# A change to a kernel

A Trainium2 kernel in raw Bass. Each change is traced through the code before it is run; then its result is given, and at the end why.

## The inputs

From the reference program:

~~~python
D_MODEL = 2048
BATCH = 1
SEQ = 256
DEPTH = 1
PLE_DIM = 256
ATTN_HEADS = 16
ATTN_KV_HEADS = 4
ATTN_HEAD_DIM = 64
ATTN_GROUP = ATTN_HEADS // ATTN_KV_HEADS
ATTN_Q_WIDTH = ATTN_HEADS * ATTN_HEAD_DIM
ATTN_KV_WIDTH = ATTN_KV_HEADS * ATTN_HEAD_DIM
WINDOW = 128
ATTN_BLOCK = 128
ROPE_THETA = 10000.0
HGRN_WIDTH = D_MODEL // 2
HGRN_EXPAND = 128
HGRN_HEADS = HGRN_WIDTH // HGRN_EXPAND
HGRN_DK = HGRN_EXPAND
HGRN_DV = HGRN_WIDTH // HGRN_HEADS
HGRN_CHUNK = 64
D_FF = ((8 * D_MODEL + 3 * 256 - 1) // (3 * 256)) * 256
RMS_EPS = 1e-6
IN_SIZES = (ATTN_Q_WIDTH, ATTN_KV_WIDTH, ATTN_KV_WIDTH,
            HGRN_HEADS * HGRN_DK, HGRN_HEADS * HGRN_DK, HGRN_HEADS * HGRN_DV, HGRN_HEADS * HGRN_DV,
            D_MODEL, D_MODEL)
IN_WIDTH = sum(IN_SIZES)
DEPTH_2 = 2
D_FOURIER = D_MODEL // 2
FOURIER_GROUPS = 8
FOURIER_GROUP_DIM = D_FOURIER // FOURIER_GROUPS
V_HEAD_DIM = 128
D_ATTN = D_MODEL // 2
N_HEADS = D_ATTN // V_HEAD_DIM
QK_NOPE_DIM = 128
def setup_inputs(seed=0):
    out = dict(first_inputs(seed))
    for name, value in second_inputs(seed + 1).items():
        if name != "x":
            out[name + "_2"] = value
    return out
def setup_inputs(seed=0):
    import zlib
    import numpy as np
    out = dict(_drawn_inputs(seed))
    spreads = {}
    factors = {'attn_sinks': 3.077,
     'hgrn_gnorm': 3.795,
     'g_mix_post': 3.887,
     'g_ffn_pre': 3.934,
     'g_ffn_post': 5.387,
     'g_ple_pre': 8.0,
     'g_ple_post': 5.672,
     'b_ada_2': 8.0,
     'q_norm_2': 8.0,
     'w_q_b_2': 4.884,
     'kv_norm_2': 8.0}
    for name, (base, spread) in spreads.items():
        noise = np.random.default_rng([zlib.crc32(name.encode()), seed]).standard_normal(out[name].shape)
        drawn = base * np.exp(spread * noise) if base else spread * noise
        out[name] = __import__('jax').numpy.asarray(drawn.astype(out[name].dtype))
    for name, factor in factors.items():
        out[name] = (out[name] * factor).astype(out[name].dtype)
    return out
~~~

## The kernel

This version passes the check below. Parts that the changes do not touch are left out, as marked.

~~~python
from collections import deque
from contextlib import ExitStack
from dataclasses import dataclass
import numpy as np
import concourse.bass as bass
from concourse import mybir
# ... lines 7 to 12 stand in the diff
P = 128
D = 2048
DFF = 5632
EPS = 1e-6
MAGIC = 12582912.0
ALPHA = 4.0 ** 0.25
TWO_PI = 2.0 * np.pi
C1 = 6.28125
# ... lines 21 to 24 left out
FPARTS = ((0, 4), (4, 8), (8, 11))
# ... lines 26 to 33 left out
def constants():
# ... lines 35 to 42 left out
    for n, L in enumerate(LEVELS):
# ... lines 44 to 47 left out
    half = 32
# ... lines 49 to 64 left out
class Block:
# ... lines 66 to 74 left out
    split: int = 0
# ... lines 76 to 82 left out
def plan():
    b = []
    def add(name, n, w, row0, nk, n0, nw, ph, pair0=0, **k):
# ... lines 86 to 96 left out
    for n in range(4):
        add("wo", n, "w_out", 0, 16, 512 * n, 512, "H2", evict="dve", split=4 if n == 3 else 0)
    for z, (p0, p1) in enumerate(FPARTS):
# ... lines 100 to 107 left out
    for n in range(4):
        add("pgate", n, "w_ple_gate", 0, 16, 512 * n, 512, "Y3", whole="hwx" if n == 0 else "",
            split=8 if n == 3 else 0)
    for l in range(2):
# ... lines 112 to 126 left out
        for n in range(4):
            add(f"wo{l}", n, f"w_out_2@{l}", 0, 16, 512 * n, 512, z5, evict="dve", split=8 if n == 3 else 0)
    return b
BLK = plan()
INDEX = {(b.name, b.n): i for i, b in enumerate(BLK)}
SLOTS = []
UNITS = []
for _i, _b in enumerate(BLK):
# ... lines 135 to 137 left out
    _c = _nu - _b.split
    SLOTS += [(_i, u, (0, 1)) for u in range(_c)]
    if _b.split:
        SLOTS += [(_i, u, (0,)) for u in range(_c, _nu)]
        _b.half = len(SLOTS) - 1
# ... lines 143 to 145 left out
def blk(name, n=0):
    return BLK[INDEX[name, n]]
def slot(name, n=0, u=0):
    return blk(name, n).first + u
# ... lines 150 to 155 left out
LENT = [("Y", -1, None, last_unit("qkv", 2), "Y1"),
        ("H", slot("pgate", 1), last_unit("pproj", 3), last_unit("pgate", 3), "H50"),
        ("H", slot("wo0", 1), last_unit("za0", 1), last_unit("wo0", 3), "H51"),
        ("H", slot("wo1", 1), last_unit("za1", 1), last_unit("wo1", 3), "")]
def most(t):
    if t < 8:
        return t + 2 + max(0, t - 4) // 2
    for b in BLK:
        if b.name == "wo0" and b.split and b.half < t <= b.last:
            return b.g0 + b.nk // 2 + 1 + (t == b.last)
        if b.split and not b.turned and b.half < t <= b.last:
# ... lines 167 to 170 left out
    place, at = [], {}
# ... lines 172 to 183 left out
        at[t] = []
# ... lines 185 to 200 left out
def modulation_after():
    mixing = [i for i, b in enumerate(BLK) if (b.name == "gates" and b.n >= 6) or b.name in ("wa", "wh", "gate", "up", "down")
              or b.name == "wo"]
    order = [BLK[i].g0 + u for i in mixing for u in range(BLK[i].nk // 2)]
    edge = order.index(last_unit("wo", 3))
    ok = [g for j, g in enumerate(order) if j >= 4 and not edge - 4 < j <= edge + 14 and j < len(order) - 4]
    out, n = {}, 0
    for j, g in enumerate(ok):
        m = -(-256 * (j + 1) // len(ok))
        out[g] = list(range(n, m))
        n = m
    assert n == 256
    return out
MOD_AFTER = modulation_after()
# ... lines 215 to 221 stand in the diff
    mod: int
    place: object
    prev: object
    why: str
ITEMS, ITEM_OF, MOD_ITEM, ITEMS_AT, WINDOW_LAST = [], {}, {}, {}, {}
def items():
    old = {}
    ring, now = deque(), None
    for t in range(-1, NS):
        ITEMS_AT[t] = []
        for g in SPLIT_AT[t]:
            for m in [-1] + MOD_AFTER.get(g, []):
# ... lines 234 to 245 left out
                ITEMS.append(Item(g if m < 0 else -1, m, key, old.get((key, p[2])), p[2]))
                old[key, p[2]] = i
# ... lines 248 to 255 left out
class Sig:
    def __init__(self, sem):
        self.sem, self.n, self.count, self.sure = sem, 0, {}, False
    def up(self, *key, by=1):
        self.n += by
        if self.sure:
            assert self.count[key] == self.n, key
        else:
            assert key not in self.count, key
        self.count[key] = self.n
        return self.sem, by
    def dma(self, *key):
        return self.up(*key, by=16)
    def at(self, *key):
        return self.sem, self.count[key] if self.sure else 0
    def name(self, *key):
        self.count[key] = self.n
# ... lines 273 to 290 left out
    def wait_ge(self, sem, v):
        if self.seen.get(id(sem), 0) < v:
            self.i.wait_ge(sem, v)
            self.seen[id(sem)] = v
# ... lines 295 to 433 left out
def program(nc, A, out):
    es = ExitStack()
    with es:
# ... lines 437 to 448 left out
        HH = sb("hh", [P, 16, 256], F32R)
        HL = sb("hl", [P, 16, 256], F32R)
        AH = sb("ah", [P, 16, 256], F32R)
        AL = sb("al", [P, 16, 256], F32R)
        AR = sb("arena", [P, 88 * 256])
        BANK = [es.enter_context(nc.psum_tensor(f"bank{i}", [P, 512], F32)) for i in range(8)]
        S = Sigs(lambda name: es.enter_context(nc.semaphore(name)))
        OPND = {"H": (HH, HL), "Y": (AH, AL)}
        bank_of = {}
        def kb(off, size):
            return AR[:, off * 256:(off + size) * 256]
        def two(off, size):
            return kb(off, size).rearrange("p (m n) -> p m n", m=2)
        def raw_at(place):
            kind, i = place
            return RAW[:, i, :] if kind == "raw" else kb(i, 4)
        def landed(place):
            return S.get(f"d_{place[0]}{place[1]}")
        def split_at(g):
# ... lines 468 to 470 left out
            hi, lo = OPND[op]
            ks = slice(4 * i, 4 * i + 4)
            return hi[:, ks, :].rearrange("p k t -> p (k t)"), lo[:, ks, :].rearrange("p k t -> p (k t)")
# ... lines 474 to 494 left out
        WP, WT, GB2 = ST[:, 144:146], kb(8, 1)[0:2, 128:256], kb(10, 6)[0:2, :]
# ... lines 496 to 498 left out
        ZERO = kb(58, 1)
# ... lines 500 to 502 left out
        LB8, LB1 = kb(13, 1)[:, 0:16].rearrange("p (a c) -> p a c", a=2), kb(13, 1)[:, 16:24]
        RW = kb(14, 2)
        LBR = kb(32, 8).rearrange("p (a n) -> p a n", a=2)
        JUNK = kb(58, 2)
        AQT = kb(56, 8).rearrange("p (b s t) -> p b s t", b=2, s=4)
        AKT = kb(64, 2).rearrange("p (b t) -> p b t", b=2)
        AV, TA, TB, TC = two(66, 2), two(40, 4), two(44, 4), two(68, 4)
        TQ_ = [TA, two(48, 4)]
        TKV, ON = two(52, 4), two(48, 8)
        QT, KT, BT = (kb(o, 8).rearrange("p (b m h t) -> p b m h t", b=2, m=2, h=4) for o in (0, 8, 16))
        V, HG = two(24, 8), two(32, 8)
        GA = two(40, 16)
        GB = [two(o, 4) for o in (56, 60, 0, 4)]
# ... lines 516 to 521 stand in the diff
        WF_ = [kb(o, 4).rearrange("p (g n) -> p g n", g=8) for o in (56, 53)]
        AB = kb(80, 8).rearrange("p (m g n) -> p m g n", m=2, g=8)
        TX, TT2 = [two(0, 4), two(4, 4)], [kb(8, 2), kb(10, 2)]
        FY, FZ, CU = two(12, 8), two(29, 8), kb(37, 5)[:, 0:8 * 129].rearrange("p (g n) -> p g n", g=8)
        NB = kb(45, 1)[0:8, 0:129]
        QN = kb(29, 8).rearrange("p (h t) -> p h t", h=8)
        QR = kb(20, 4).rearrange("p (h t) -> p h t", h=4)
        KR = kb(24, 1)
        VN, ZT = two(54, 8), two(80, 4)
        TQ, TRK, TS = two(0, 4), two(4, 4), two(8, 4)
        KN = kb(45, 8).rearrange("p (h t) -> p h t", h=8)
        QV, QA, QB = two(0, 4), two(4, 4), two(8, 4)
        YA = two(37, 8)
        ONE, GBC, PART = kb(9, 1)[:, 0:128], kb(9, 1)[:, 128:160].rearrange("p (k c) -> p k c", k=2), kb(9, 1)[:, 160:166]
        JG, JZ, ZG3 = kb(9, 1)[:, 176:192], kb(60, 2), kb(62, 2)
        JA, JV, W3 = kb(8, 2), kb(10, 2), kb(12, 2)
        PB = [kb(o, 2).rearrange("p (h k) -> p h k", h=2) for o in (25, 27)]
        PT2 = [kb(84, 2), kb(62, 2)]
        GW, LG, LB = kb(0, 8), kb(32, 8), kb(40, 8)
        Z, DG = two(16, 16), kb(8, 1)[0:16, 0:128]
        xd = A["x"].rearrange("b (m p) d -> p (b m) d", p=P)
        od = out.rearrange("b (m p) d -> p (b m) d", p=P)
        def att_s(half):
            return kb(72 + 8 * half, 4).rearrange("p (h k) -> p h k", h=4)
        def att_p(half):
            return kb(76 + 8 * half, 4)
# ... lines 548 to 550 left out
        def hg_e(b):
            return kb(64 + 4 * b, 4)
        def hg_s(b):
            return kb(72 + 4 * b, 4).rearrange("p (m h t) -> p m h t", m=2, h=4)
        def hg_at(off, m_step, L, l_size):
            return bass.AP(tensor=AR[:, :].tensor, offset=off, ap=[[88 * 256, P], [m_step, 2], [2 * L, 256 // L], [1, l_size]])
        def hg_cut(k, L):
            o = 256 * k
            return hg_at(o, 512 + L, L, L), hg_at(o + L, 512 - L, L, L), hg_at(o + L - 1, 513, L, 1)
        def hg_x(b):
            return kb(80 + 2 * b, 2).rearrange("p (h t) -> p h t", h=4)
        def hg_stat(b, k):
            return ST[:, 56 + 16 * b + 8 * k:56 + 16 * b + 8 * k + 8]
# ... lines 564 to 569 stand in the diff
        BEFORE = {"H2": last_unit("gates", 7), "Y2": last_unit("wh", 3), "H30": last_unit("wo", 3),
                  "H31": last_unit("down", 3), "H32": last_unit("down", 7), "H4": last_unit("down", 7),
                  "Y3": last_unit("up", 10), "Y40": last_unit("pgate", 3), "Y41": last_unit("wo0", 3),
                  "Y50": last_unit("vb0", 1), "Y51": last_unit("vb1", 1)}
        def before(ph, p):
            if (ph, p // 2) in OP_LENT:
                return OP_LENT[ph, p // 2]
            return BEFORE[f"Y4{ph[2]}" if ph[:2] == "Y5" and p < 4 else ph] if ph != "H1" else None
        def drive(eng, main, stages):
            live = []
            for t in range(-1, NS + 40):
# ... lines 581 to 592 left out
                for g in list(live):
                    try:
                        next(g)
# ... lines 596 to 603 left out
        def sp(e):
            i = e.i
            def item(n):
# ... lines 607 to 610 left out
                elif it.why == "hgrn":
                    e.wait_ge(*S.p_op.at("Y1", 7))
                    e.wait_ge(*S.v_hgrn.at(1, "n", 1))
                elif it.why == "merged":
                    e.wait_ge(*S.p_op.at("H2", 7))
# ... lines 616 to 626 left out
                i.dma_start(dst, src).then_inc(*landed(it.place).dma(n))
            def x_t(p):
                a, b = 512 * p if p else -XC, 512 * p + 512
                i.dma_start(AR[:, 40 * 256 + a:40 * 256 + b], A["x_t"][:, XC + a:XC + b]).then_inc(*S.get(f"d_xt{p}").dma())
            def x_nat(c):
                cs = slice(512 * c, 512 * c + 512)
                i.dma_start(X0[:, :, cs], xd[:, :, cs]).then_inc(*S.get(f"d_x{c}").dma())
# ... lines 634 to 646 left out
            i.dma_start(CST[:, 0:K_IF], A["k_cst"]).then_inc(*S.d_cst.dma())
            i.dma_start(SINK, A["attn_sinks"].partition_broadcast(P).rearrange("p a n -> p (a n)")).then_inc(*S.d_sink.dma())
            i.dma_start(GN, A["hgrn_gnorm"].partition_broadcast(P).rearrange("p a n -> p (a n)")).then_inc(*S.d_gn.dma())
            for n in range(10, len(ITEMS)):
                item(n)
            for m in range(2):
                for n in (3, 0, 1, 2) if m else range(4):
                    e.wait_ge(*S.v_ln.at(1, m, n))
                    i.dma_start(od[:, m, n * 512:(n + 1) * 512], XR[:, m, n * 512:(n + 1) * 512]).then_inc(*S.d_out.dma(m, n))
            e.wait_ge(*S.d_out.at(1, 2))
        def pool(e):
            i = e.i
            e.wait_ge(*S.a_op.at("H1", 3))
            i.dma_start(CCOL[:, :], A["c_col"]).then_inc(*S.d_ccol.dma())
            i.dma_start(BCOL[:, :], A["b_col"]).then_inc(*S.d_bcol.dma())
            i.dma_start(LB8, A["hgrn_lb_logits"].rearrange("a (p c) -> p a c", c=8)).then_inc(*S.d_lb8.dma())
# ... lines 663 to 670 left out
            def lb():
# ... lines 672 to 674 left out
                i.dma_start(A["lb_row"].rearrange("a (p c) -> p a c", c=8), LB8).then_inc(*S.d_lbw.dma())
                e.wait_ge(*S.d_lbw.at())
                for a in range(2):
                    i.dma_start(LBR[:, a, :], A["lb_row"][a:a + 1, :].partition_broadcast(P)
                                .rearrange("p a n -> p (a n)")).then_inc(*S.d_lbr.dma(a))
# ... lines 680 to 687 left out
            def wa(n):
                yield
                cs = slice(n * 512, (n + 1) * 512)
                e.wait_ge(*S.p_op.at("Y1", 7))
                e.wait_ge(*S.p_hgrn.at(1, "o", 1))
                i.dma_start(XR[:, :, cs], xd[:, :, cs]).then_inc(*S.get(f"d_xr{n}").dma())
# ... lines 694 to 701 left out
            def wo_root(m):
                e.wait_ge(*S.v_rms.at("wo", m))
# ... lines 704 to 716 left out
            def pn():
                e.wait_ge(*S.p_unit.at(last_unit("wo", 3)))
                e.wait_ge(*S.v_res.at("Y2", 3))
                i.dma_start(PN, A["p_t"]).then_inc(*S.d_pn.dma())
                yield
            def prefetch(l):
                if l == 0:
                    e.wait_ge(*S.v_op.at("H4", 7))
                    e.wait_ge(*S.v_item.at(WINDOW_LAST["merged"]))
                    e.wait_ge(*S.a_sq.at("Y3", 3, 1))
                else:
                    e.wait_ge(*S.p_mla.at(0, 1, 3, "o"))
                    e.wait_ge(*S.p_mla.at(0, 0, 3, "o"))
                    e.wait_ge(*S.p_op.at("Y50", 7))
                i.dma_start(CS_[l], A["k_cs"].rearrange("(k p) n -> p k n", p=P)).then_inc(*S.d_mix.dma(l, 0))
                i.dma_start(CC_[l], A["k_cc"]).then_inc(*S.d_mix.dma(l, 1))
                i.dma_start(WF_[l], A["w_fmix_2"][l].rearrange("g c d -> c g d")).then_inc(*S.d_mix.dma(l, 2))
# ... lines 734 to 740 left out
            def fourier(l):
# ... lines 742 to 744 left out
                i.dma_start(CU[64:65, 0::2, :], NB[1::2, :]).then_inc(*S.d_ny.dma(l, 0))
                i.dma_start(CU[0:1, 1::2, :], NB[0::2, :]).then_inc(*S.d_ny.dma(l, 1))
# ... lines 747 to 757 left out
            def gate_row(l):
# ... lines 759 to 761 left out
                i.dma_start(A["g_row"][l].rearrange("(r c) -> r c", c=P), DG).then_inc(*S.d_grow.dma(l))
                e.wait_ge(*S.d_grow.at(l))
                i.dma_start(GW, A["g_row"][l:l + 1, :].partition_broadcast(P).rearrange("p a n -> p (a n)")).then_inc(*S.d_gw.dma(l))
            def ln_rows(l):
                e.wait_ge(*S.p_op.at(f"Y5{l}", 7))
                e.wait_ge(*S.p_mla.at(l, 1, 3, "o"))
                if l == 0:
                    for k, name in enumerate(("ln_g_2", "ln_b_2")):
                        i.dma_start(GBC[:, k, :], A[name][0:1, :].rearrange("a (p c) -> (a p) c", c=16)).then_inc(*S.d_gb.dma(k))
                for k, name in enumerate(("ln_g_2", "ln_b_2")):
                    i.dma_start(GB2[k:k + 1, :], A[name][l:l + 1, 0:1536]).then_inc(*S.d_gw2.dma(l, k))
# ... lines 773 to 786 left out
        def pe(e):
# ... lines 788 to 806 left out
            def t_pair(ph, p, nat):
                four(bank((ph, p), S.v_op, ph, p), nat).then_inc(*S.p_op.up(ph, p))
# ... lines 809 to 819 left out
            def unit(t):
# ... lines 821 to 824 left out
                if t == bl.first and b >= 2:
                    e.wait_ge(*(S.v_ev if BLK[b - 2].evict == "dve" else S.a_ev).at(b - 2))
                hi, lo = pair_of(bl.ph, bl.pair0 + u)
                wh, wl = split_at(g)
                op, first, last = (bl.ph, bl.pair0 + u), u == 0, u == bl.nk // 2 - 1
                if bl.whole and u == 0:
                    for z in bl.whole:
# ... lines 832 to 836 left out
                        else:
                            e.wait_ge(*S.v_op.at(*op))
                        for q in range(2):
                            if z == "h" and q:
                                e.wait_ge(*S.a_op.at(*op))
# ... lines 842 to 845 left out
                    x.then_inc(*S.p_unit.up(g))
                    return
                e.wait_ge(*S.v_item.at(ITEM_OF[g]))
                e.wait_ge(*S.v_op.at(*op))
                if bl.turned:
# ... lines 851 to 856 left out
                    if 1 in ms:
                        x.then_inc(*S.p_unit.up(g))
# ... lines 859 to 866 left out
                if 1 in ms:
                    x.then_inc(*S.p_unit.up(g))
# ... lines 869 to 881 left out
            def att(half):
                s, pt = att_s(half), att_p(half)
                for kvb in range(2):
                    e.wait_ge(*S.a_q.at(kvb, 1))
                    e.wait_ge(*S.a_k.at())
                    for n in range(2):
# ... lines 888 to 918 left out
                        for g in range(4):
                            for kt in range(nb):
                                for r in (0, 64):
                                    p0 = (g * nb + kt) * P + r
# ... lines 923 to 946 left out
            def hq(b):
                yield
                yield
                e.wait_ge(*S.a_ev.at(INDEX["hq", b]))
# ... lines 951 to 953 left out
            def hgrn(b):
                E, s, x = hg_e(b), hg_s(b), hg_x(b)
                for n, L in enumerate((128,) + LEVELS):
# ... lines 957 to 985 left out
                e.wait_ge(*S.a_ev.at(INDEX["hv", b]))
# ... lines 987 to 1014 left out
                        t = tr(bk[:, j * P:(j + 1) * P], ADA[l][:, (3 * h + j) * P:(3 * h + j + 1) * P])
                    t.then_inc(*S.p_mod.up(l, h))
                    yield
            def res_pair(ph, p):
                e.wait_ge(*S.v_res.at(ph, p // 2))
                t_pair(ph, p, XR[:, :, p * 256:(p + 1) * 256])
            def up(c):
# ... lines 1022 to 1027 stand in the diff
                    yield
            def mix(l):
                e.wait_ge(*S.d_mix.at(l, 2))
                for g in range(2):
                    bk = bank(("mix", l, g), S.a_mix, l, g)
                    mm(bk[:, :].rearrange("p (g n) -> p g n", g=4), CC_[l][:, g * P:(g + 1) * P], WF_[l][:, g::2, :],
                       True, True).then_inc(*S.p_mix.up(l, g))
            def h_pair(l, p):
                e.wait_ge(*S.a_norm.at(l, p // 2))
                e.wait_ge(*S.v_norm.at(l, p // 2))
                ph, nat = f"H5{l}", TX[p // 2 % 2][:, :, p % 2 * 256:(p % 2 + 1) * 256]
                t_pair(ph, p, nat)
            def h_turn(l, p):
                e.wait_ge(*S.a_norm.at(l, p // 2))
                e.wait_ge(*S.v_norm.at(l, p // 2))
                ph, nat = f"H5{l}", TX[p // 2 % 2][:, :, p % 2 * 256:(p % 2 + 1) * 256]
                for q, sig in enumerate((S.v_aff, S.a_aff)):
                    bk = bank((ph, p, q), sig, l, p)
                    for m in range(2):
                        t = tr(bk[:, m * P:(m + 1) * P], nat[:, m, q * P:(q + 1) * P])
                    t.then_inc(*(S.p_op.up(ph, p) if q else S.p_opa.up(ph, p)))
# ... lines 1049 to 1074 left out
            def cq(l):
                yield
                yield
                e.wait_ge(*S.a_ev.at(INDEX[f"cq{l}", 0]))
# ... lines 1079 to 1081 left out
            def ckv(l):
                yield from range(3)
                e.wait_ge(*S.a_ev.at(INDEX[f"ckv{l}", 0]))
# ... lines 1085 to 1113 left out
            def mla(l, z):
                pt = PT2[z]
                for j in range(4):
                    if z == 0:
                        e.wait_ge(*S.a_qr.at(l, j // 2))
                        e.wait_ge(*S.a_ev.at(INDEX[f"qn{l}", j // 2]))
                        e.wait_ge(*S.a_ev.at(INDEX[f"kn{l}", j // 2]))
# ... lines 1121 to 1148 left out
                    e.wait_ge(*S.a_ev.at(INDEX[f"vb{l}", j // 2]))
# ... lines 1150 to 1181 left out
        def act(e):
# ... lines 1183 to 1190 left out
            def copy(o, x, scale=1.0):
                return f(o, x, ACTF.Copy, scale=scale)
            def acc(b, m, n=512):
                return BANK[2 * (b % 2) + m][:, 0:n]
            def ended(name, n=0):
                e.wait_ge(*S.p_unit.at(last_unit(name, n)))
                return INDEX[name, n]
            def high(t):
                for n in ITEMS_AT[t]:
                    it = ITEMS[n]
                    if it.unit >= 0:
# ... lines 1202 to 1204 left out
                        if PLACE[g][1] is not None:
                            e.wait_ge(*S.p_unit.at(PLACE[g][1]))
                        copy(split_at(g)[0][:, 0:w], raw_at(it.place)[:, 0:w]).then_inc(*S.a_hi.up(g))
            def split(ph, p, scale=None):
                hi = pair_of(ph, p)[0]
                e.wait_ge(*S.p_op.at(ph, p))
                if before(ph, p) is not None:
                    e.wait_ge(*S.p_unit.at(before(ph, p)))
                ps = BANK[bank_of[ph, p]][:, :].rearrange("p (k t) -> p k t", k=2)
                if scale is None:
                    copy(hi, ps).then_inc(*S.a_op.up(ph, p))
                else:
                    x = copy(hi[:, 0, :], ps[:, 0, :], scale=scale[0])
                    if p == 0:
                        x.then_inc(*S.a_tile.up(ph))
                    copy(hi[:, 1, :], ps[:, 1, :], scale=scale[1]).then_inc(*S.a_op.up(ph, p))
            def begin():
                e.wait_ge(*S.v_zero.at())
                copy(ZERO[:, 129:130], ZERO[:, 128:129]).then_inc(*S.a_pre.up())
            def x_split(p):
                hi = pair_of("H1", p)[0]
# ... lines 1226 to 1229 left out
                copy(hi[:, 1, :], XT[:, 2 * p + 1, :], scale=XCOL[:, 2 * p + 1:2 * p + 2]).then_inc(*S.a_op.up("H1", p))
# ... lines 1231 to 1252 left out
            def q(b):
# ... lines 1254 to 1259 left out
                for s in range(2):
                    e.wait_ge(*S.p_q.at(b, s))
                    copy(AQT[:, b, 2 * s:2 * s + 2, :].rearrange("p s t -> p (s t)"), BANK[bank_of["q", b, s]][:, :]).then_inc(*S.a_q.up(b, s))
                    yield
            def kv():
# ... lines 1265 to 1272 left out
                copy(AKT.rearrange("p b t -> p (b t)"), BANK[bank_of["k"]][:, :]).then_inc(*S.a_k.up())
            def att(half):
                s, pt = att_s(half), att_p(half)
                for kvb in range(2):
                    for n in range(2):
# ... lines 1278 to 1297 left out
                        copy(pt[:, 0:512], BANK[bank_of["t", half, kvb, n, 0]][:, :]).then_inc(*S.a_att.up(half, kvb, n, "c", 0))
# ... lines 1299 to 1365 left out
            def hgrn(b):
                E, x = hg_e(b), hg_x(b)
                for n in range(8):
# ... lines 1369 to 1373 left out
                    if n == 0:
                        e.wait_ge(*S.p_hgrn.at(b, 0))
                        e.wait_ge(*S.p_att.at(1, 1, 1, "o"))
                        copy(x.rearrange("p h t -> p (h t)"), BANK[bank_of["hg", b, 0]][:, :]).then_inc(*S.a_hgrn.up(b, "x"))
# ... lines 1378 to 1382 left out
                for m in range(2):
                    e.wait_ge(*S.p_hgrn.at(b, "o", m))
                    copy(O[:, m, :], BANK[bank_of["hgo", b, m]][:, :]).then_inc(*S.a_hgrn.up(b, "o", m))
                    yield
                yield from range(5)
                for p in range(2):
                    split("Y1", 4 + 2 * b + p)
                    yield
            def gates(n):
                z = ended("gates", n)
                if n < 4:
                    e.wait_ge(*S.p_op.at("Y1", 3))
# ... lines 1395 to 1404 left out
            def wh(n):
# ... lines 1406 to 1408 left out
                for p in range(2 * n, 2 * n + 2):
                    split("H2", p)
# ... lines 1411 to 1417 left out
            def wo(n):
                z = ended("wo", n)
                e.wait_ge(*S.v_add.at(0))
                for m in range(2):
                    square(JUNK, acc(z, m), SS[:, m, n:n + 1], S.a_sq, "wo", n, m)
                yield
            def wo_half():
                z = INDEX["wo", 3]
                e.wait_ge(*S.p_half.at(z))
                square(JUNK, acc(z, 0), SS[:, 0, 3:4], S.a_sq, "wo", 3, 0)
                yield
            def wo_end():
                z = ended("wo", 3)
                square(JUNK, acc(z, 1), SS[:, 1, 3:4], S.a_sq, "wo", 3, 1)
            def res_pair(ph, p):
                c = COL["ffn" if ph == "Y2" else "ple"] + 2 * p
                split(ph, p, [COLS[:, c:c + 1], COLS[:, c + 1:c + 2]])
            def after(ph, _):
                for n in range(4):
                    e.wait_ge(*S.v_res.at(ph, n))
                    e.wait_ge(*S.v_rms.at(*(("wo", 1) if ph == "Y2" else (ph,))))
# ... lines 1439 to 1443 left out
            def gate(c):
                z = ended("gate", c)
                e.wait_ge(*S.v_r1.at("Y2"))
                if c > 1:
                    e.wait_ge(*S.v_ev.at(INDEX["up", c - 2]))
                for m in range(2):
                    x = f(G_[c % 2][:, m, :], acc(z, m), ACTF.Silu, scale=R1[:, m:m + 1])
                x.then_inc(*S.a_ev.up(z))
# ... lines 1452 to 1461 stand in the diff
                cs = slice(n * 512, (n + 1) * 512)
                if part == 0:
                    z = ended("down", n)
                    e.wait_ge(*S.v_res.at("Y2", 3))
                    for m in range(2):
                        x = copy(YR[:, m, cs], acc(z, m))
                    x.then_inc(*S.a_ev.up(z))
                elif part == 2:
                    e.wait_ge(*S.v_ev.at(INDEX["down", 8 + n]))
                    for m in range(2):
                        square(JUNK, YR[:, m, cs], SS[:, m, n:n + 1], S.a_sq, "down", n, m)
                yield
            def pn_t():
                e.wait_ge(*S.d_pn.at())
                e.wait_ge(*S.p_unit.at(before("H4", 7)))
                copy(pair_of("H4", 7)[0], PN).then_inc(*S.a_op.up("H4", 7))
                yield
            def pproj(n):
                z = ended("pproj", n)
                e.wait_ge(*S.v_item.at(WINDOW_LAST["merged"]))
                for m in range(2):
                    x = copy(E_[:, m, n * 512:(n + 1) * 512], acc(z, m))
# ... lines 1484 to 1502 left out
            def pg_a(m):
                z, G = INDEX["pgate", 3], G_[1][:, m, :]
# ... lines 1505 to 1527 left out
            def row_pair(l):
                e.wait_ge(*S.p_lw.at(l))
                copy(WT, BANK[bank_of["lw", l]][0:2, 0:P]).then_inc(*S.a_lw.up(l))
# ... lines 1531 to 1533 left out
            def mix(l):
                for g in range(2):
# ... lines 1536 to 1541 left out
                    copy(AB[:, 0, g::2, :], ps)
                    copy(AB[:, 1, g::2, :], ps, scale=CST[:, K_SG + g:K_SG + g + 1]).then_inc(*S.a_mix.up(l, g))
            def norm(l, n):
                if n == 0:
                    e.wait_ge(*S.v_pre.at(l, "nm"))
                if n > 1:
                    e.wait_ge(*S.p_op.at(f"H5{l}", 2 * n - 3))
# ... lines 1549 to 1553 left out
            def h_free(ph, p):
                if before(ph, p) is not None:
                    e.wait_ge(*S.p_unit.at(before(ph, p)))
            def h_pair(l, p):
                ph = f"H5{l}"
                hi, (scale, bias) = pair_of(ph, p)[0], h_columns(l, p)
                e.wait_ge(*S.p_op.at(ph, p))
# ... lines 1561 to 1566 left out
                f(hi[:, 1, :], ps[:, 1, :], ACTF.Identity, scale=scale[1], bias=bias[1]).then_inc(*S.a_op.up(ph, p))
            def h_affine(l, p):
                ph, T = f"H5{l}", TT2[p % 2].rearrange("p (k t) -> p k t", k=2)
                scale, bias = h_columns(l, p)
                e.wait_ge(*S.p_op.at(ph, p))
                e.wait_ge(*S.v_op.at(ph, p - 2))
                f(T[:, 1, :], BANK[bank_of[ph, p, 1]][:, 0:256], ACTF.Identity, scale=scale[1], bias=bias[1]).then_inc(*S.a_aff.up(l, p))
            def h_split(l, p):
# ... lines 1575 to 1578 left out
                copy(pair_of(ph, p)[0], T).then_inc(*S.a_op.up(ph, p))
# ... lines 1580 to 1585 left out
            def fourier(l):
# ... lines 1587 to 1589 left out
                copy(NB, BANK[bank_of["ny", l]][0:8, 0:129]).then_inc(*S.a_ny.up(l))
                for j in range(4):
# ... lines 1592 to 1594 left out
                    copy(CU[64:P, 2 * j:2 * j + 2, :], ps[64:P, ::-1, 0:129]).then_inc(*S.a_four.up(l, j))
                    yield
            def cq(l):
                z = ended(f"cq{l}")
                e.wait_ge(*S.p_op.at(f"H5{l}", 7))
# ... lines 1600 to 1609 left out
            def ckv(l):
# ... lines 1611 to 1628 left out
                copy(KR, BANK[bank_of["kr", l]][:, 0:256]).then_inc(*S.a_kr.up(l))
# ... lines 1630 to 1655 left out
            def qr(l):
                z = ended(f"qr{l}")
                e.wait_ge(*S.p_op.at(f"Y4{l}", 5))
# ... lines 1659 to 1662 left out
                for b in range(2):
                    e.wait_ge(*S.p_qr.at(l, b))
                    copy(QR[:, 2 * b:2 * b + 2, :].rearrange("p j t -> p (j t)"), BANK[bank_of["qr", l, b]][:, :]).then_inc(*S.a_qr.up(l, b))
# ... lines 1666 to 1692 left out
            def gate_row(l):
                e.wait_ge(*S.p_dg.at(l))
                e.wait_ge(*S.p_qr.at(l, 1))
                copy(DG, BANK[bank_of["dg", l]][0:16, 0:P]).then_inc(*S.a_dg.up(l))
                yield
            def wo2(l, n):
                e.wait_ge(*S.p_op.at(f"Y5{l}", 7))
# ... lines 1700 to 1730 left out
        def dve(e):
            i = e.i
            def tt(o, a, b, op):
                return i.tensor_tensor(o, a, b, op)
# ... lines 1735 to 1747 left out
            def ended(name, n=0):
                e.wait_ge(*S.p_unit.at(last_unit(name, n)))
# ... lines 1750 to 1753 left out
            def held(t):
                for n in ITEMS_AT[t]:
                    it = ITEMS[n]
                    raw = raw_at(it.place)
                    if it.unit >= 0:
# ... lines 1759 to 1762 left out
                        tt(wl[:, 0:w], raw[:, 0:w], wh[:, 0:w].bitcast(F32), ALU.subtract).then_inc(*S.v_item.up(n))
# ... lines 1764 to 1773 left out
            def split(ph, p, scale=None):
                hi, lo = pair_of(ph, p)
                e.wait_ge(*S.a_op.at(ph, p))
                ps = BANK[bank_of[ph, p]][:, :].rearrange("p (k t) -> p k t", k=2)
                if scale is None:
                    tt(lo, ps, hi.bitcast(F32), ALU.subtract).then_inc(*S.v_op.up(ph, p))
                else:
                    stt(lo[:, 0, :], ps[:, 0, :], scale[0], hi[:, 0, :].bitcast(F32), ALU.mult, ALU.subtract)
                    stt(lo[:, 1, :], ps[:, 1, :], scale[1], hi[:, 1, :].bitcast(F32), ALU.mult, ALU.subtract).then_inc(*S.v_op.up(ph, p))
# ... lines 1783 to 1785 left out
            def x_split(p):
                hi, lo = pair_of("H1", p)
                e.wait_ge(*S.a_op.at("H1", p))
                stt(lo[:, 0, :], XT[:, 2 * p, :], XCOL[:, 2 * p:2 * p + 1], hi[:, 0, :].bitcast(F32), ALU.mult, ALU.subtract)
                stt(lo[:, 1, :], XT[:, 2 * p + 1, :], XCOL[:, 2 * p + 1:2 * p + 2], hi[:, 1, :].bitcast(F32), ALU.mult,
                    ALU.subtract).then_inc(*S.v_op.up("H1", p))
# ... lines 1792 to 1837 left out
            def q(b):
                yield
                e.wait_ge(*S.a_ev.at(INDEX["qkv", b]))
# ... lines 1841 to 1849 left out
            def kv():
                yield
                e.wait_ge(*S.a_ev.at(INDEX["qkv", 2]))
# ... lines 1853 to 1908 left out
            def lb():
                e.wait_ge(*S.d_lb8.at())
                then(tt(LB1, LB8[:, 0, :], LB8[:, 1, :], ALU.max), S.v_lb, "max")
                tt(LB8, LB8, LB1.unsqueeze(1).to_broadcast([P, 2, 8]), ALU.subtract).then_inc(*S.v_lb.up("sub"))
# ... lines 1913 to 1918 left out
            def hf(b):
                cs = slice(b * 512, (b + 1) * 512)
                yield
                e.wait_ge(*S.a_ev.at(INDEX["hf", b]))
# ... lines 1923 to 1935 left out
            def hgrn(b):
# ... lines 1937 to 1995 left out
                e.wait_ge(*S.a_ev.at(INDEX["hg", b]))
# ... lines 1997 to 2006 left out
            def wa(n):
                z = ended("wa", n)
                e.wait_ge(*S.a_ev.at(INDEX["gates", n]))
# ... lines 2010 to 2012 left out
                x.then_inc(*S.v_ev.up(z))
                yield
            def wh(n):
                z = ended("wh", n)
                e.wait_ge(*S.a_ev.at(INDEX["gates", 4 + n]))
# ... lines 2018 to 2022 left out
                e.wait_ge(*S.v_ev.at(INDEX["wa", n]))
# ... lines 2024 to 2029 left out
                for p in range(2 * n, 2 * n + 2):
                    split("H2", p)
# ... lines 2032 to 2043 left out
            def wo_row(n, m):
                cs = slice(n * 512, (n + 1) * 512)
                e.wait_ge(*S.a_sq.at("wo", n, m))
                e.wait_ge(*S.d_row.at("mix"))
                return tt(YR[:, m, cs], acc(INDEX["wo", n], m), GR[:, cs], ALU.mult)
            def wo(n):
# ... lines 2050 to 2053 left out
                x.then_inc(*S.v_ev.up(INDEX["wo", n]))
                yield
            def wo_root(m):
                o = SSUM[:, m:m + 1]
                e.wait_ge(*S.a_sq.at("wo", 3, m))
                then(red(o, SS[:, m:m + 1, :], ALU.add), S.v_rms, "wo", m, 0)
                ts(o, o, 1.0 / D, EPS, ALU.mult, ALU.add).then_inc(*S.v_rms.up("wo", m))
                then(wo_row(3, m), S.v_ev if m else S.v_evh, INDEX["wo", 3])
            def wo_add(n, m):
                cs = slice(n * 512, (n + 1) * 512)
                e.wait_ge(*S.get(f"d_xr{n}").at())
                e.wait_ge(*S.g_rms.at("wo", m))
# ... lines 2066 to 2075 left out
            def close(ph, _):
                e.wait_ge(*S.a_sq.at("down", 3, 1))
# ... lines 2078 to 2093 left out
            def res_pair(ph, p):
                c = COL["ffn" if ph == "Y2" else "ple"] + 2 * p
                split(ph, p, [COLS[:, c:c + 1], COLS[:, c + 1:c + 2]])
# ... lines 2097 to 2102 left out
                yield
                if ph == "Y3":
                    i.tensor_copy(XE, SSUM[:, 1:2])
                e.wait_ge(*S.g_rms.at(ph, 2))
                i.tensor_copy(R1, RSTD).then_inc(*S.v_r1.up(ph))
            def up(c):
                z = ended("up", c)
# ... lines 2110 to 2123 stand in the diff
            def down(n):
                part, n = divmod(n, 4)
                cs = slice(n * 512, (n + 1) * 512)
                if part:
                    z = ended("down", 4 * part + n)
                    if part == 1:
                        e.wait_ge(*S.a_ev.at(INDEX["down", n]))
                    else:
                        e.wait_ge(*S.v_ev.at(INDEX["down", 4 + n]))
                    for m in range(2):
                        x = tt(YR[:, m, cs], acc(z, m), YR[:, m, cs], ALU.add)
                    x.then_inc(*S.v_ev.up(z))
                yield
                if part == 2 and n < 3:
                    yield
                    e.wait_ge(*S.a_sq.at("down", n, 1))
# ... lines 2140 to 2143 left out
            def pn_t():
                hi, lo = pair_of("H4", 7)
                e.wait_ge(*S.a_op.at("H4", 7))
                tt(lo, PN, hi.bitcast(F32), ALU.subtract).then_inc(*S.v_op.up("H4", 7))
                yield
            def pgate(n):
                cs = slice(n * 512, (n + 1) * 512)
                yield
                e.wait_ge(*S.a_ev.at(INDEX["pgate", n]))
                e.wait_ge(*S.a_ev.at(INDEX["pproj", n]))
# ... lines 2154 to 2163 left out
            def pg_v():
# ... lines 2165 to 2169 left out
                stt(v, mv[:, 1:2], EPS, v, ALU.add, ALU.subtract).then_inc(*S.v_pre.up(0, 3))
            def pg_last():
                cs = slice(1536, 2048)
                e.wait_ge(*S.a_ev.at(INDEX["pgate", 3]))
# ... lines 2174 to 2188 left out
                then(tt(v, v, MV[:, 1, 0:1], ALU.subtract), S.v_pre, 0, "ve")
            def pg_a(m):
# ... lines 2191 to 2193 left out
                e.wait_ge(*(S.a_ev if m else S.a_evh).at(INDEX["pgate", 3]))
# ... lines 2195 to 2220 left out
            def norm(l, n):
                e.wait_ge(*(S.v_ln.at(0, 1, n) if l else S.v_sum.at("pg", 1, n)))
                if n > 1:
                    e.wait_ge(*S.p_op.at(f"H5{l}", 2 * n - 3))
# ... lines 2225 to 2229 left out
            def h_low(l, p):
                ph = f"H5{l}"
                hi, lo = pair_of(ph, p)
                e.wait_ge(*S.v_aff.at(l, p))
                e.wait_ge(*S.a_op.at(ph, p))
                tt(lo, TT2[p % 2].rearrange("p (k t) -> p k t", k=2), hi.bitcast(F32), ALU.subtract).then_inc(*S.v_op.up(ph, p))
            def h_pair(l, p):
                e.wait_ge(*S.a_op.at(f"H5{l}", p))
# ... lines 2238 to 2246 left out
            def u(l, n):
                yield
                e.wait_ge(*S.a_ev.at(INDEX[f"u{l}", n]))
# ... lines 2250 to 2267 left out
            def cq(l):
                e.wait_ge(*S.a_ev.at(INDEX[f"cq{l}", 0]))
# ... lines 2270 to 2302 left out
            def zf(l, n):
                yield
                e.wait_ge(*S.a_ev.at(INDEX[f"zf{l}", n]))
# ... lines 2306 to 2315 left out
            def za(l, n):
                yield
                e.wait_ge(*S.a_ev.at(INDEX[f"za{l}", n]))
# ... lines 2319 to 2329 left out
            def qr(l):
                yield
                e.wait_ge(*S.a_ev.at(INDEX[f"qr{l}", 0]))
# ... lines 2333 to 2396 left out
            def ln_k():
# ... lines 2398 to 2413 left out
                stt(CV, KC[:, 5:6], EPS, CV, ALU.add, ALU.subtract).then_inc(*S.v_lk.up(5))
                yield
            def ln_v():
# ... lines 2417 to 2421 left out
                stt(v, mv[:, 1:2], EPS, v, ALU.add, ALU.subtract).then_inc(*S.v_pre.up(1, 3))
# ... lines 2423 to 2547 left out
~~~

## The check

Each version is built for the chip and then run in the instruction-level simulator with its race detector on. The run must end, and the outputs must be finite and agree with the reference within bounds. A version can fail by a data race, a semaphore race, a deadlock, NaN or inf, wrong values, a read of memory that it has not written, or a refusal by the build. The simulator fills memory that was never written with NaN and refuses most reads of bytes that still belong to an earlier tile. The race detector takes semaphore waits and drains, with what follows from them, as order. Queue order serves between TensorE's matmuls and transposes, except in the row-tile case below; on another engine it does not order a compute instruction's write after an earlier compute instruction's read, whatever the distance. It also counts as data races, when nothing orders them, two engines on one PSUM bank and 32-partition quadrant, reads included; two matmuls from different row tiles of one tiling mode into one bank and quadrant; and two Pool instructions in which different Q7 cores both read or both write the same 16 partitions, the cores being counted from each operand's start partition. A wait on an engine's compute instruction covers its earlier compute instructions. Most reads of SBUF or PSUM bytes last written under another tensor's name are refused, padding included.

## Change 1, to the kernel above

~~~diff
--- before.py
+++ after.py
@@ -7,6 +7,7 @@
 F32 = mybir.dt.float32
 F32R = mybir.dt.float32r
 I32 = mybir.dt.int32
+U16 = mybir.dt.uint16
 ALU = mybir.AluOpType
 ACTF = mybir.ActivationFunctionType
 AX = mybir.AxisListType
@@ -215,7 +216,7 @@
 WINDOWS = [((16, 20, 24, 28), -1, 23, "start"),
            ((8, 12, 16, 20, 24, 28), slot("gates", 6) + 1, slot("wo", 0) - 2, "hgrn"),
            ((8, 12), slot("wo", 0) - 1, slot("gate", 0) - 1, "hgrn"),
-           ((40, 44, 48, 52, 60), slot("wo", 0) + 6, slot("down", 11) + 3, "merged")]
+           ((52, 60), slot("wo", 0) + 6, slot("down", 11) + 3, "merged")]
 @dataclass
 class Item:
     unit: int
@@ -516,6 +517,8 @@
         ADA = [kb(80, 3), kb(83, 3)]
         XR, YR, GR = two(64, 16), two(16, 16), kb(32, 8)
         G_, U_ = [two(0, 4), two(4, 4)], [two(8, 4), two(12, 4)]
+        TURNED, TURN = kb(40, 4), kb(44, 4).bitcast(U16)
+        HALVES = kb(48, 4).bitcast(U16)
         E_, PN = two(40, 16), kb(56, 2).rearrange("p (k t) -> p k t", k=2)
         CS_ = [kb(o, 3)[:, 0:2 * 258].rearrange("p (k n) -> p k n", k=2) for o in (61, 48)]
         CC_ = [kb(o, 1) for o in (60, 52)]
@@ -564,6 +567,13 @@
         def mla_stat(z, j, k):
             o = 166 + 12 * z + 6 * (j % 2) + 2 * k
             return ST[:, o:o + 2]
+        def last_pair(c):
+            z, p0 = next((z, a) for z, (a, b) in enumerate(FPARTS) if a <= c < b)
+            return f"H3{z}", 2 * (c - p0) + 1
+        def flat(half):
+            return TURN.rearrange("p (m z k t) -> p m z k t", m=2, z=2, k=4)[:, :, half, :, :]
+        def word(half):
+            return TURNED.bitcast(U16).rearrange("p (k m t z) -> p m k t z", k=4, m=2, z=2)[:, :, :, :, half]
         def pair_of(ph, p):
             hi, lo = OPND[ph[0]]
             return hi[:, 2 * p:2 * p + 2, :], lo[:, 2 * p:2 * p + 2, :]
@@ -1022,6 +1032,8 @@
                 yield
                 yield
                 z = next(z for z, (a, b) in enumerate(FPARTS) if a <= c < b)
+                if c < 10:
+                    return
                 e.wait_ge(*S.v_ev.at(INDEX["up", c]))
                 for p in range(2):
                     t_pair(f"H3{z}", 2 * (c - FPARTS[z][0]) + p, U_[c % 2][:, :, p * 256:(p + 1) * 256])
@@ -1452,10 +1464,33 @@
                 yield
             def up(c):
                 yield
-                yield
-                z = next(z for z, (a, b) in enumerate(FPARTS) if a <= c < b)
+                z, (p0, p1) = next((z, ab) for z, ab in enumerate(FPARTS) if ab[0] <= c < ab[1])
+                if c < 10:
+                    e.wait_ge(*S.v_ev.at(INDEX["up", c]))
+                    nat = U_[c % 2].bitcast(U16).rearrange("p m (n z) -> p m n z", z=2)
+                    for half in range(2):
+                        x = copy(HALVES.rearrange("p (m z n) -> p m z n", m=2, z=2)[:, :, half, :], nat[:, :, :, half])
+                    x.then_inc(*S.a_halves.up(c))
+                    e.wait_ge(*S.a_halves.at(c))
+                    if c:
+                        e.wait_ge(*S.v_word.at(c - 1))
+                    i.dma_start_transpose(TURN.rearrange("p (j t) -> p j t", t=P), HALVES).then_inc(*S.d_turn.dma(c))
+                    yield
+                    yield
+                    e.wait_ge(*S.d_turn.at(c))
+                    if c:
+                        e.wait_ge(*S.v_op.at(*last_pair(c - 1)))
+                    copy(word(0), flat(0)).then_inc(*S.a_word.up(c))
+                    yield
+                    q = 2 * (c - p0)
+                    e.wait_ge(*S.v_word.at(c))
+                    e.wait_ge(*S.p_unit.at(before(f"H3{z}", q)))
+                    copy(OPND["H"][0][:, 2 * q:2 * q + 4, :].rearrange("p k t -> p (k t)"), TURNED).then_inc(*S.a_op.up(f"H3{z}", q + 1))
+                    S.a_op.name(f"H3{z}", q)
+                    return
+                yield
                 for p in range(2):
-                    split(f"H3{z}", 2 * (c - FPARTS[z][0]) + p)
+                    split(f"H3{z}", 2 * (c - p0) + p)
                     yield
             def down(n):
                 part, n = divmod(n, 4)
@@ -2110,14 +2145,26 @@
                 e.wait_ge(*S.a_ev.at(INDEX["gate", c]))
                 part = next(z for z, (a, b) in enumerate(FPARTS) if a <= c < b)
                 if c > 1:
-                    k = c - 2
-                    old = next(z for z, (a, b) in enumerate(FPARTS) if a <= k < b)
-                    e.wait_ge(*S.p_op.at(f"H3{old}", 2 * (k - FPARTS[old][0]) + 1))
+                    e.wait_ge(*S.a_halves.at(c - 2))
                 for m in range(2):
                     x = stt(U_[c % 2][:, m, :], acc(z, m), R1[:, m:m + 1], G_[c % 2][:, m, :], ALU.mult, ALU.mult)
                 x.then_inc(*S.v_ev.up(z))
                 yield
                 yield
+                if c < 10:
+                    yield
+                    e.wait_ge(*S.d_turn.at(c))
+                    if c:
+                        e.wait_ge(*S.a_op.at(*last_pair(c - 1)))
+                    i.tensor_copy(word(1), flat(1)).then_inc(*S.v_word.up(c))
+                    yield
+                    ph, q = last_pair(c)
+                    q -= 1
+                    e.wait_ge(*S.a_op.at(ph, q + 1))
+                    hi, lo = (t[:, 2 * q:2 * q + 4, :].rearrange("p k t -> p (k t)") for t in OPND["H"])
+                    tt(lo, TURNED, hi.bitcast(F32), ALU.subtract).then_inc(*S.v_op.up(ph, q + 1))
+                    S.v_op.name(ph, q)
+                    return
                 for p in range(2):
                     split(f"H3{part}", 2 * (c - FPARTS[part][0]) + p)
                     yield
~~~

### Trace

1. Hunks in order.
- `U16` is added.
- The "merged" window loses arena places 40, 44 and 48 and keeps 52 and 60.
- New views: `TURNED` (units 40-43, fp32), `TURN` (44-47, u16), `HALVES` (48-51, u16).
- Helpers `last_pair`, `flat` and `word` are added.
- PE `up(c)` does no transposes for c < 10.
- ACT `up(c)`, c < 10, splits `U_` into 16-bit halves, issues a DMA transpose, copies the low halves into `TURNED`, then copies `TURNED` to `HH`. Its new signals are `a_halves`, `d_turn` and `a_word`.
- DVE `up(c)` waits on `a_halves.at(c - 2)` instead of `p_op`, copies the high halves (`v_word`), then writes `HL`.

2. Shapes. `U_[c % 2]` is [128, 2, 512] fp32, so as u16 it is [128, 2, 1024], and `nat[:, :, :, half]` is [128, 2, 512] at step 2. `HALVES` holds 4·256·2 = 2048 u16, laid out (m=2, z=2, n=512). The transpose should give `TURN[p, j, t]` = `HALVES[t, 128j+p]`, with j = 8m+4z+k. `flat` cuts (m, z, k, t) as 2·2·4·128 = 2048, which agrees. `word(half)` is 4·2·128·2 = 2048 u16, permuted to (m, k, t), so both sides are [128, 2, 4, 128]. As fp32, `TURNED` is k-major, 256 tokens per k. For c=0, q=0 it fills k 0-3 of `HH`; for c=9 in part (8, 11), q=2 and it fills k 4-7. Each pair owns two k, which matches `pair_of`.

3. Are the values exact? ScalarE and VectorE compute in fp32, and a u16 is below 2^24, so the halves survive. Half 0 is the low half-word and goes back to z=0. No PSUM write is narrow, since all these operands are in SBUF. Legality of the transpose: the Trainium skill's DMA page wants an HWDGE queue, a 2-byte dtype, an SBUF destination and partitions in multiples of 16. ACT issues it, with u16 and 128 partitions. That page names bf16 and fp16; whether the builder balks at u16 is not shown. No other transposing stream appears in the printed lines.

4. Arena. Units 40-51 were `GA` before and are `E_` (40-55) after. Window places there are dropped, so the raw ring no longer lands in them. `E_` is written in `pproj`, after `ended("pproj", n)`; PE reaches that unit only after down units that waited on `v_op` of H3, hence after the last `TURNED` reads. The last of the older `GA` reads are transposes for H2, long before `v_ev` of up 0. A smaller ring makes SP wait more; the ring lines are left out.

5. `HALVES` and `TURN`. Trip c=0: ACT waits for `v_ev` of up 0, writes `HALVES`, waits `a_halves.at(0)`, then issues the DMA. So the DMA reads finished bytes. At c=1 `HALVES` is overwritten after ACT waited `d_turn.at(0)`. DMA 1 overwrites `TURN`: DVE's read of trip 0 is covered by `v_word.at(0)`; ACT's own read by `flat(0)` is covered by `a_halves.at(1)`, an increment on a later ACT instruction. `U_[0]` at c=2 is rewritten after `a_halves.at(0)`. At c=10, `a_halves.at(8)` exists; trip 10 then uses the old PE path.

6. `TURNED`, writes after earlier reads. At c=1 ACT writes `word(0)` after `v_op.at(*last_pair(0))`; DVE's subtract of trip 0 had waited `a_op` of that pair, so ACT's own earlier read is covered too. DVE writes `word(1)` after `a_op.at(*last_pair(0))`. DVE's own earlier read: its stt of up 1 follows that subtract, ACT waits for that `v_ev`, and `d_turn.at(1)` carries it back to DVE. Ordered.

7. `TURNED`, reads after writes. DVE's subtract reads both halves: it waits `a_op.at(ph, q + 1)`, which ACT raises after waiting `v_word.at(c)`, so DVE's own write is covered, and the ACT increment covers the earlier `word(0)`. Now ACT: `copy(word(0), flat(0)).then_inc(*S.a_word.up(c))`, a yield, then `e.wait_ge(*S.v_word.at(c))`, a `p_unit` wait, and a copy that reads all of `TURNED`. Is `word(0)` ordered before that read? `a_word` is new, and the diff contains no `.at` for it: the signal is raised and never waited on.

8. Does something else carry it? `v_word.at(0)` belongs to DVE's `tensor_copy(word(1), flat(1))`, which waited only `d_turn.at(0)`, and from c=1 also `a_op` of the previous pair. All of these precede ACT's `word(0)` of the same trip. `before(f"H3{z}", q)` names old units: for z=0 the last unit of wo 3, for z=1 the last of down 3. A `p_unit` of an old block says nothing about ACT's latest copy. Between the two copies lies one slot, in which `high` may run; its printed wait is on the earlier user of a split place, and its copies are ACT's own. `word(0)` and `word(1)` both come after three yields, so DVE has no printed reason to have seen a later ACT instruction. For c=4 and c=9 the wait list is the same.

9. Does ACT queue order serve? Of the engines' compute instructions, the check gives queue order to TensorE's matmuls and transposes only, the row-tile case apart, and takes semaphores and drains as order. The Trainium skill's Vector page measures a stale same-engine read after write with no semaphore; it also reports the same for a ScalarE accumulator output used as the next op's scale operand. The kernel's own idiom agrees: `h_low` waits on `v_aff`, DVE's own signal, and DVE `down` waits on its own `v_ev`. So the pair `word(0)` write and `TURNED` read on ACT is unordered, in every trip 0 to 9.

10. Deadlock: ACT's last stage needs DVE `word(1)`, which needs the DMA and trip c-1 only; DVE's subtract needs ACT's copy. No cycle. The last pairs of up 3 are H30 pairs 6 and 7, which are the last operands that its down blocks use.

11. Weighing. Layout, transpose and buffer reuse come out consistent. The one open edge is ACT reading back its own low half-words with no wait on `a_word`, met first at c=0 and on every schedule. Forecast: the race detector is expected to report it. A refusal of the u16 transpose by the builder is a lesser possibility, as is a detector that lets this same-engine read pass.

Verdict before the run: it fails with a data race (chance of passing: 22 in 100).

### Result

The version failed with a data race.

~~~text
RaceCondition: Single-core race (core 0)
READ(arena) without proper synchronization with prior op WRITE(arena) which is Activation instruction #462, but this READ is only synchronized with Activation instructions through #460.
Prior Instruction I-3226 : ACT Activation wait:S[d_turn]>=16 out=[dt.uint16@arena_set+20480:[[45056, 128], [256, 2], [512, 4], [2, 128]]] in=[dt.uint16@arena_set+22528:[[45056, 128], [1024, 2], [1, 512]], 0, 1, 0] func=ActivationFunctionType.Copy  update:S[a_word]++1
Current Instruction I-3231 : ACT Activation wait:S[v_word]>=1 out=[dt.float32r@hh_set:[[4096, 128], [1, 1024]]] in=[dt.float32@arena_set+10240:[[22528, 128], [1, 1024]], 0, 1, 0] func=ActivationFunctionType.Copy  update:S[a_op]++1
~~~

## Trying a fix

Steps 7 and 9 found this fault. Activation I-3226 (#462, `a_word`) is the write of `word(0)`, and I-3231 reads `TURNED` at 10240 while synchronized only through #460. ACT must wait on `a_word` before that copy; its increment already exists and serves trips 0 to 9.

~~~diff
--- before.py
+++ after.py
@@ -1484,4 +1484,5 @@
                     yield
                     q = 2 * (c - p0)
+                    e.wait_ge(*S.a_word.at(c))
                     e.wait_ge(*S.v_word.at(c))
                     e.wait_ge(*S.p_unit.at(before(f"H3{z}", q)))
~~~

The added wait orders the low half-words before ACT's read of `TURNED` in every trip. The awaited increment sits on an earlier ACT instruction, so no cycle arises and no count changes. The other uses of `HALVES`, `TURN` and `TURNED` appear to be ordered by printed waits. What remains is that the race may have hidden a later fault: the values after the u16 transpose, or an access in left-out lines to units 40 to 51. Chance of passing: 85 in 100.

The patched version passed the check.

The run confirms that the added wait closes the reported race and that no second fault lay behind it in the simulator; the patched version was not run on a chip. The patch cures the fault, keeps the whole change and gives up only the chance to start the read-back before `word(0)` completes. "ACT must wait on `a_word`" is too strong: the check also takes "semaphore waits and drains" as order, so a drain there is another mend.

## Why change 1 failed

The deciding rule is in the check: semaphore waits and drains, with what follows from them, make order, and queue order serves between TensorE's matmuls and transposes, except in the row-tile case, but not between two compute instructions of another engine. Before the change, ACT's `split` read a PSUM bank after `p_op`, so ACT never read back its own write here.

Whether a chip would be harmed is unclear: the Trainium skill's Vector page reports stale same-engine reads, for ScalarE of an accumulator output used as `scale`; here the write is a plain copy.

The trace in hindsight. The deciding steps 7, 8 and 9 hold.

The pass of the patched version settles, for the build and the simulator, the doubts on the u16 transpose (step 3), the arena (step 4), buffer reuse (steps 5 and 6) and deadlock (step 10).

Steps 5 and 6, and with them the try's remark on the other uses of the buffers, assumed how trips interleave, for example that the stt of up 1 follows the subtract of up 0; most of the body of `drive`, which decides this, is left out. Step 4 leaned on left-out block order and ring lines.

To carry over. When a change makes one engine fill part of a buffer and later read the whole buffer back, check for something that orders the read after that engine's own write: a wait on the write's increment or on that of a later compute instruction of that engine, a signal that follows from such a wait, or a drain. Of that engine's own work, a partner's signal covers only what the partner had itself waited for, and what follows from that.
